# A change to a kernel

A Trainium2 kernel in raw Bass. Each change is traced through the code before it is run; then its result is given, and at the end why.

## The inputs

From the reference program:

~~~python
D_MODEL = 1024
BATCH = 1
SEQ = 256
DEPTH = 1
CHUNK = 64
Q_BLOCK = 128
RMS_EPS = 1e-6
ROPE_THETA = 10000.0
MAX_STREAM_OFFSET_CHUNKS = 512
DA_HEADS = 8
DA_HEAD_DIM = 64
DA_QK_WIDTH = DA_HEADS * 2 * DA_HEAD_DIM
DA_V_DIM = 2 * DA_HEAD_DIM
DA_V_WIDTH = DA_HEADS * DA_V_DIM
MLA_HEADS = 8
MLA_Q_RANK = 384
MLA_KV_RANK = 256
MLA_NOPE_DIM = 128
MLA_ROPE_DIM = 64
MLA_V_DIM = 128
MLA_QK_DIM = MLA_NOPE_DIM + MLA_ROPE_DIM
MLA_V_WIDTH = MLA_HEADS * MLA_V_DIM
IN_SPLITS = (DA_QK_WIDTH, DA_QK_WIDTH, DA_V_WIDTH, MLA_Q_RANK, MLA_KV_RANK, MLA_ROPE_DIM,
             D_MODEL, D_MODEL)
IN_COLS = sum(IN_SPLITS)
D_FF = ((8 * D_MODEL // 3 + 255) // 256) * 256
RET_HEADS = 8
RET_QK_DIM = 64
RET_V_DIM = 128
DSA_HEADS = 8
DSA_HEAD_DIM = 64
DSA_KV_LATENT = 128
IDX_HEADS = 8
IDX_DIM = 64
IDX_TOPK = 256
N_BUCKETS = 32
MAX_DISTANCE = 128
N_GROUPS = 4
EXPERTS_PER_GROUP = 4
N_EXPERTS = N_GROUPS * EXPERTS_PER_GROUP
EXPERT_FF = 256
EXPERT_TOPK = 2
MOE_BLOCK = 4096
def setup_inputs(seed=0):
    out = dict(first_inputs(seed))
    for name, value in second_inputs(seed + 1).items():
        if name != "x":
            out[name + "_2"] = value
    return out
def setup_inputs(seed=0):
    import zlib
    import numpy as np
    out = dict(_drawn_inputs(seed))
    spreads = {}
    factors = {'q_a_norm': 6.802,
     'kv_a_norm': 4.676,
     'b_ada_2': 8.0,
     'norm_mix_g_2': 5.597,
     'ret_gn_g_2': 8.0,
     'dsa_kv_norm_g_2': 8.0,
     'rel_bias_2': 6.849,
     'b_gate_2': 8.0,
     'norm_ffn_g_2': 5.275,
     'b_group_router_2': 8.0,
     'b_expert_router_2': 8.0}
    for name, (base, spread) in spreads.items():
        noise = np.random.default_rng([zlib.crc32(name.encode()), seed]).standard_normal(out[name].shape)
        drawn = base * np.exp(spread * noise) if base else spread * noise
        out[name] = __import__('jax').numpy.asarray(drawn.astype(out[name].dtype))
    for name, factor in factors.items():
        out[name] = (out[name] * factor).astype(out[name].dtype)
    return out
~~~

## The kernel

This version passes the check below. Parts that the changes do not touch are left out, as marked.

~~~python
from contextlib import ExitStack
import numpy as np
import concourse.bass as bass
from concourse import mybir
F32 = mybir.dt.float32
F32R = mybir.dt.float32r
I32 = mybir.dt.int32
ALU = mybir.AluOpType
ACT = mybir.ActivationFunctionType
AX = mybir.AxisListType
P = 128
D = 1024
S = 256
NT = S // P
DK = D // P
CHUNK = 64
HEADS = 8
W = 512
UK = 2
UW = UK * W
NSLOT = 4
# ... lines 22 to 35 left out
N_EXP = 16
GROUPS, PER_GROUP = 4, 4
# ... lines 38 to 44 left out
SC_W = P + S
# ... lines 46 to 69 left out
def shape_constants():
# ... lines 71 to 80 left out
    half = np.arange(32, dtype=np.float32)
# ... lines 82 to 118 left out
    for name, nk, engine in order:
# ... lines 120 to 130 left out
def plan_turns():
# ... lines 132 to 174 left out
    order += [(f"moe{e}", "dve") for e in range(N_EXP)]
    turns, count, names = {}, {"act": 0, "dve": 0}, []
    for number, (name, engine) in enumerate(order):
        count[engine] += 1
        turns[name] = (number, engine, count[engine])
        names.append(name)
    return turns, names
BLOCKS, BLOCK_NAMES, N_UNITS = plan_blocks()
# ... lines 183 to 190 stand in the diff
def gate_up_unit(p):
# ... lines 192 to 224 stand in the diff
    def __call__(self, instruction):
        self.mark(instruction)
# ... lines 227 to 230 left out
    def wait(self):
        self.engine.wait_ge(self.done, self.n)
def two_blocks(nc, ins, consts, one_hot_d, small_d, lambda_d, router_d, rel_rows, out):
    ctx = ExitStack()
    with ctx:
# ... lines 236 to 243 left out
        def sem(name):
            return ctx.enter_context(nc.semaphore(name))
# ... lines 246 to 249 left out
        a_hi = sb("a_hi", [P, DK, S], F32R)
        a_lo = sb("a_lo", [P, DK, S], F32R)
        b_hi = sb("b_hi", [P, 5, S], F32R)
        b_lo = sb("b_lo", [P, 5, S], F32R)
# ... lines 254 to 260 left out
        mix = sb("mix", [P, SC_W])
# ... lines 262 to 264 left out
        router_hi = sb("router_hi", [P, DK, 20], F32R)
        router_lo = sb("router_lo", [P, DK, 20], F32R)
# ... lines 267 to 273 left out
        bases = sb("bases", [P, 4], I32)
# ... lines 275 to 283 left out
        sco = psum("sco", [P, 2, W])
        ident = cst[:, C_ID:C_ID + P]
# ... lines 286 to 291 left out
        xn, _ = carve(0, NT, D)
# ... lines 293 to 311 left out
        n_small = len(SMALL)
        SP_W = n_small * P
        xn_lo, xn_hi = (arena_r[:, 2 * a * D:2 * (a + 1) * D].rearrange("p (t n) -> p t n", t=NT) for a in range(2))
        y_hi, y_lo = (arena_r[:, (2 + a) * D:(3 + a) * D] for a in range(2))
# ... lines 316 to 322 left out
        gates_p, slot_gate = arena[:, 5296:5328], arena[:, 5328:5344]
        y_slots = [lin[:, 1, :], turn[:, 1, :]]
# ... lines 325 to 335 left out
                         arena[:, 11776:13824].rearrange("p (s n) -> p s n", s=2))
        def hi_tiles(u, n=1):
# ... lines 338 to 344 stand in the diff
        hid, _ = carve(4608, NT, EW)
        y_bank = [[lin[:, 2, :], lin[:, 3, :]], [sco[:, 0, :], sco[:, 1, :]]]
        cols = {}
        for name, n in (("neg_half", 4), ("ms", 4), ("lam", 12), ("pos", 2), ("nmax", 8), ("rsum", 8), ("rinv", 8),
                        ("best", 8), ("bn", 12), ("route", 32), ("gates", 32), ("half_r", 2)):
            at = sum(cols[c][1] for c in cols)
            cols[name] = (at, n)
        ss_at = sum(n for _, n in cols.values())
# ... lines 353 to 357 left out
        for name, width, eps, n, tokens in JOBS:
# ... lines 359 to 379 left out
        used = sem("units_used")
        evac = {"act": sem("blocks_evacuated_by_act"), "dve": sem("blocks_evacuated_by_dve")}
        turned = sem("turn_bank_filled")
        freed = {"act": sem("turn_bank_freed_by_act"), "dve": sem("turn_bank_freed_by_dve")}
# ... lines 384 to 414 left out
        xn_ready = sem("normalised_rows_ready")
# ... lines 416 to 438 left out
        route_in = sem("router_exponents_wanted")
# ... lines 440 to 446 stand in the diff
        placed = sem("places_of_tokens_ready")
        rows_hi_ready = sem("rows_of_tokens_hi_ready")
        rows_lo_ready = sem("rows_of_tokens_lo_ready")
        gates_ready = sem("gates_in_order_ready")
        side_filled = sem("spare_bank_filled")
        side_hi = sem("spare_bank_hi_ready")
# ... lines 453 to 458 stand in the diff
        pool_step = sem("pool_step")
# ... lines 460 to 486 left out
        def _(sp):
# ... lines 488 to 504 left out
            def load_slice(u, e, down, shift=0):
                if not down:
                    for half in range(2):
                        for w in ("w_ffn_gate", "w_ffn_up"):
                            free_slot(u, shift)
                            src = k_tiles(w)[:, 4 * half:4 * half + 4, bass.ds(e * EW, EW)]
                            sp.dma_start(raw[:, u % NSLOT, :].rearrange("p (k n) -> p k n", k=4), src)\
                              .then_inc(landed[u % NSLOT], 16)
                            u += 1
                else:
                    for k in range(2):
                        free_slot(u, shift)
                        src = ins["w_ffn_down"][0, bass.ds(e * EW + k * P, P), :]
                        sp.dma_start(raw[:, u % NSLOT, :], src).then_inc(landed[u % NSLOT], 16)
# ... lines 519 to 534 left out
            def free_raw(u):
# ... lines 536 to 542 stand in the diff
            def load_gate_up(p, e):
                u = gate_up_unit(p)
                for half in range(2):
                    for w in ("w_exp_gate_2", "w_exp_up_2"):
                        free_raw(u)
                        src = ins[w][0, bass.ds(e, 1)].rearrange("e (k p) n -> p (e k) n", p=P)
                        sp.dma_start(raw_tiles(u)[:, 0, :].rearrange("p (k n) -> p k n", k=4),
                                     src[:, 4 * half:4 * half + 4, :]).then_inc(landed[RAW_AT[u][0]], 16)
                        u += 1
            def load_down(p, e):
                u = down_unit(p)
                for k in range(2):
                    free_raw(u)
                    src = ins["w_exp_down_2"][0, bass.ds(e, 1)].rearrange("e f n -> (e f) n")
                    sp.dma_start(raw_tiles(u)[:, 0, :], src[k * P:(k + 1) * P, :]).then_inc(landed[RAW_AT[u][0]], 16)
# ... lines 558 to 580 stand in the diff
            sp.dma_start(x[:, 1, :], ins["x"][0, P:S, :]).then_inc(x_in[1], 16)
            load("in0", parts=(1, 2, 3))
            load("in1")
            with sp.Fori(1, 3) as i:
                for j in range(2):
                    load("in0", i * (2 * W) + j * W, i * 8, BLOCKS["in0"][1] + 4 * j, True)
            def load_early(n):
                if n == 0:
                    sp.wait_ge(rows_used, 1)
                if n == 1:
                    sp.wait_ge(roped_qk, 1)
                if n >= 3:
                    sp.wait_ge(ada_done, n - 2)
# ... lines 594 to 602 left out
            sp.dma_start(rows[:, 1, :], row_source("ln_mix_post")).then_inc(rows_in[1], 16)
# ... lines 604 to 640 left out
        def _(pool):
# ... lines 642 to 663 left out
            def norm_job(name):
                number, at, width, eps, n, n_act, n_dve, tokens = jobs[name]
# ... lines 666 to 706 left out
            def ada_early(n):
                k, half = n % DK, n // DK
# ... lines 709 to 762 left out
            pool.wait_ge(copied, HEADS)
# ... lines 764 to 770 stand in the diff
                                       hi_tiles(u)[:, 0, :].bitcast(F32), ALU.subtract).then_inc(lo_pool, 1)
            norm_jobs("fin.0", "fin.1")
        @block.scalar
        def _(act):
            split_at = [0]
# ... lines 776 to 782 stand in the diff
                    return
                s = u % NSLOT
                act.wait_ge(landed[s], 16 * (u // NSLOT + 1) + shift * 4)
                if u >= NSLOT or looped:
                    act.wait_ge(used, u - NSLOT + 1 + shift)
                act.activation(w_hi[:, s, :], raw[:, s, :], ACT.Copy).then_inc(hi_ready, 1)
            def split_to(n):
                while split_at[0] < min(n, N_UNITS):
                    split(split_at[0])
                    split_at[0] += 1
# ... lines 793 to 1117 left out
            split_to(u_next)
            act.wait_ge(x_ready, 2 * NT + 1)
# ... lines 1120 to 1149 stand in the diff
                for name in SIDE.get((p, step), ()):
                    act.wait_ge(side_filled, SIDE_ORDER.index(name) + 1)
                    if name.startswith("gather"):
                        act.activation(xc_hi[:, int(name[6:]), :], turn[:, 1, 0:SP_W], ACT.Copy).then_inc(side_hi, 1)
                    elif name.startswith("spread"):
                        c = slice(int(name[6:]) * P, (int(name[6:]) + 1) * P)
                        act.activation(spread[:, :, c], turn[:, 1, 0:SP_W].rearrange("p (q n) -> p q n", q=n_small),
                                       ACT.Copy).then_inc(side_free, 1)
# ... lines 1158 to 1188 stand in the diff
        @block.vector
        def _(dve):
            split_at = [0]
# ... lines 1192 to 1198 stand in the diff
                                          hi_tiles(u)[:, 0, :].bitcast(F32), ALU.subtract).then_inc(lo_ready, 1)
                    return
                s = u % NSLOT
                dve.wait_ge(hi_ready, u + 1 + shift)
                dve.tensor_tensor(w_lo[:, s, :], raw[:, s, :], w_hi[:, s, :].bitcast(F32), ALU.subtract)\
                   .then_inc(lo_ready, 1)
            def split_to(n):
                while split_at[0] < min(n, N_UNITS):
                    split(split_at[0])
                    split_at[0] += 1
# ... lines 1209 to 1216 left out
            def evacuate(name):
                number, u0, units, _, _ = BLOCKS[name]
                dve.wait_ge(used, u0 + units)
# ... lines 1220 to 1230 left out
                elif kind in ("pa", "ro"):
                    gate = gate1 if kind == "pa" else gate2
# ... lines 1233 to 1238 left out
                elif kind in ("pb", "do"):
                    gate = gate1 if kind == "pb" else gate2
# ... lines 1241 to 1701 left out
            dve.wait_ge(freed["act"], TURNS["ad9"][2])
# ... lines 1703 to 1707 left out
            dve.wait_ge(evac["dve"], BLOCKS["xo0"][4])
            dve.wait_ge(first_rows, 5)
            for t in range(NT):
                if t == 1:
# ... lines 1712 to 1714 left out
                    dve.wait_ge(used, u_next)
# ... lines 1716 to 1718 left out
                modulated("v", t, mod[:, 3 * D:4 * D])
# ... lines 1720 to 1725 stand in the diff
                return bass.AP(v.tensor, v.offset, [v.ap[0], v.ap[1], [0, n]])
# ... lines 1727 to 1731 left out
            dve.wait_ge(routed, 2)
# ... lines 1733 to 1742 left out
            dve.tensor_tensor(per(route_x, 4), gl, over(top, 4), ALU.subtract).then_inc(route_in, 1)
# ... lines 1744 to 1756 left out
            dve.wait_ge(routed, 3)
# ... lines 1758 to 1766 left out
            dve.tensor_copy(bases[:, :], choice[:, 0:4]).then_inc(bases_ready, 1)
            first_of(per(r_oh, 16), cst[:, C_W16:C_W16 + 16], 16, m)
            step(dve.scalar_tensor_tensor(out=r_em, in0=r_oh, scalar=2 * NEG, in1=r_em, op0=ALU.mult, op1=ALU.add))
            step(dve.tensor_reduce(v2, per(r_em, 16), AX.X, ALU.max))
# ... lines 1771 to 1777 stand in the diff
            step.mark(dve.tensor_scalar(w1, route_y, 1.0, None, ALU.add))
# ... lines 1779 to 1782 left out
            step.mark(dve.tensor_tensor(per(r_oh, 16), per(r_oh, 16), over(w1, 16), ALU.mult))
# ... lines 1784 to 1809 stand in the diff
                for name in SIDE.get((p, step_name), ()):
                    if name.startswith("gather"):
                        k = int(name[6:])
                        dve.wait_ge(side_hi, k + 1)
                        dve.tensor_tensor(xc_lo[:, k, :], turn[:, 1, 0:SP_W], xc_hi[:, k, :].bitcast(F32),
                                          ALU.subtract).then_inc(side_free, 1)
            expert_hidden(0)
            dve.tensor_copy(member[:, 8:16], sco[:, 1, 68:76]).then_inc(dve_step, 1)
# ... lines 1818 to 1822 left out
            step(dve.tensor_tensor(sel, by_row[:, :, 0:3], by_row[:, :, 1:4], ALU.subtract))
            step(dve.tensor_tensor(sel, sel, bass.AP(is_large.tensor, is_large.offset,
                                                     [is_large.ap[0], [0, 2 * NT], [1, n_small]]), ALU.mult))
            step(dve.tensor_tensor(sel, sel, by_row[:, :, 1:4], ALU.add))
            expert_lo(0)
            for t in range(NT):
                for q in range(n_small):
# ... lines 1830 to 1835 stand in the diff
                n = terms[0][2]
                out = gate_out[:, :, first:first + n]
                for a, (at, scalar, _) in enumerate(terms):
# ... lines 1839 to 1847 left out
            by_choice_of(5, [(5, pick(7), 3), (1, pick(4), 3)])
# ... lines 1849 to 1883 stand in the diff
                weighted(t, y_bank[t], mod[:, 5 * D:6 * D])
                step.wait()
                dve.tensor_tensor(x[:, t, :], x[:, t, :], xn[:, t, :], ALU.add).then_inc(x_ready, 1)
            dve.wait_ge(x_ready, 4 * NT)
            dve.wait_ge(rows_in[1], 32)
            for t in range(NT):
                wait_norm(f"fin.{t}")
                dve.scalar_tensor_tensor(out=xn[:, t, :], in0=x[:, t, :], scalar=rstd("fin", t), in1=rows[:, 1, :],
                                         op0=ALU.mult, op1=ALU.mult).then_inc(xn_ready, 1)
        @block.tensor
        def _(pe):
            turn_at = [0]
            unit_at = [0]
            def three(dst, l_hi, l_lo, r_hi, r_lo, start, stop):
                pe.matmul(dst, l_hi, r_hi, start=start, stop=False)
                pe.matmul(dst, l_hi, r_lo, start=False, stop=False)
                return pe.matmul(dst, l_lo, r_hi, start=False, stop=stop)
            def bank_free(name):
                number = BLOCKS[name][0]
                if number >= 2:
                    before = BLOCKS[BLOCK_NAMES[number - 2]]
                    pe.wait_ge(evac[before[3]], before[4])
# ... lines 1906 to 1910 left out
            def product_unit(name, part, shift=0, first=None, tokens=(0, 1)):
# ... lines 1912 to 1918 left out
                wh = w_hi[:, u % NSLOT, :].rearrange("p (k n) -> p k n", k=UK)
                wl = w_lo[:, u % NSLOT, :].rearrange("p (k n) -> p k n", k=UK)
                for k in range(min(UK, nk_all - part * UK)):
                    kt = part * UK + k
# ... lines 1923 to 1956 left out
            def block_loop(first, pairs, label, rows_count):
                number, u0, units, engine, count = BLOCKS[first]
# ... lines 1959 to 1969 left out
            def turn_bank(name):
# ... lines 1971 to 1973 left out
                if number >= 2:
                    _, engine, count = TURNS[TURN_NAMES[number - 2]]
# ... lines 1976 to 1997 left out
            def pairs_freed(name):
                _, engine, count = TURNS[name]
                pe.wait_ge(freed[engine], count)
# ... lines 2001 to 2110 left out
            def mlp(name, label, n, rows_label, count):
# ... lines 2112 to 2125 left out
                def first_gate_up(u):
                    for t in range(NT):
                        for half in range(2):
# ... lines 2129 to 2131 left out
                            for k in range(4):
                                kt = 4 * half + k
# ... lines 2134 to 2141 left out
                def last_down(e, u):
                    pe.wait_ge(freed["dve"], freed0 + e)
                    pe.wait_ge(lo_ready, u + 2)
                    for t in range(NT):
                        c = slice(t * P, (t + 1) * P)
                        for k in range(2):
                            s = (u + k) % NSLOT
                            for n_ in range(2):
                                wc = slice(n_ * W, (n_ + 1) * W)
                                i = three(y_bank[t][n_], b_hi[:, k, c], b_lo[:, k, c], w_hi[:, s, wc], w_lo[:, s, wc],
                                          False, k == 1)
                            if t == 1:
                                i.then_inc(used, 1)
                        if t == 0:
                            i.then_inc(first_rows, 1)
# ... lines 2157 to 2163 left out
                def down(e, u, first=False, shift=0, shift_e=0):
                    pe.wait_ge(freed["dve"], freed0 + e + shift_e)
                    for k in range(2):
                        pe.wait_ge(lo_ready, u + k + 1 + shift)
                        s = (u + k) % NSLOT
                        for n_ in range(2):
                            wc = slice(n_ * W, (n_ + 1) * W)
# ... lines 2171 to 2256 left out
            for i in range(HEADS + 2):
# ... lines 2258 to 2260 left out
                if i < HEADS:
# ... lines 2262 to 2264 left out
                    scores(sco[:, i % 2, :], idq_t[r, 4 + i // 2, :], idk_t[r, S:2 * S]).then_inc(scored, 1)
# ... lines 2266 to 2271 left out
                if i >= 2:
                    h = i - 2
                    pe.wait_ge(freed["act"], TURNS[f"dsp{h}"][2])
                    weigh(f"dso{h}", probs_t[:, h % 2, :], [dv[:, t, :] for t in range(NT)], 64)
            pe.wait_ge(freed["dve"], TURNS["dso7"][2])
            turn_rows("de", lambda t, k: col(zz[:, t, DQ:DQ + W], k), 4)
            pairs_freed("de.1")
# ... lines 2279 to 2281 left out
            block_by_rows("xo0", "mh", 3 * NT + 1, gate2, merged)
            block_by_rows("xo1")
# ... lines 2284 to 2302 stand in the diff
                    first, second = member[:, 0:GROUPS], member[:, GROUPS:2 * GROUPS]
                    pe.matmul(sco[:, 1, 64:68], every, first, start=True, stop=False)
                    pe.matmul(sco[:, 1, 64:68], every, second, start=False, stop=True)
                    pe.matmul(sco[:, 1, 68:72], before, first, start=True, stop=True)
                    pe.matmul(sco[:, 1, 72:76], every, first, start=True, stop=False)
                    pe.matmul(sco[:, 1, 72:76], before, second, start=False, stop=True).then_inc(routed, 1)
            def units_ready(u, n):
                for engine, ready in (("dve", lo_ready), ("pool", lo_pool)):
                    counts = [LO_BY[v][1] for v in range(u, u + n) if LO_BY[v][0] == engine]
                    if counts:
                        pe.wait_ge(ready, max(counts))
            def gate_up_products(t, hi, lo, u, half, k):
                kt = 4 * half + k
                rh, rl = (v[:, :, k * EW:(k + 1) * EW] for v in (hi_tiles(u + 2 * half, 2), lo_tiles(u + 2 * half, 2)))
                return three(lin[:, t, :].rearrange("p (a n) -> p a n", a=2), hi, lo, rh, rl, kt == 0, kt == DK - 1)
            def expert_first():
# ... lines 2319 to 2324 stand in the diff
                        for k in range(4):
# ... lines 2326 to 2331 stand in the diff
                            i.then_inc(used, 2)
            def side(p, step):
                for name in SIDE.get((p, step), ()):
                    n = SIDE_ORDER.index(name)
                    if n:
                        pe.wait_ge(side_free, n)
                    b = turn[:, 1, :]
                    if name.startswith("gather"):
                        k = int(name[6:])
# ... lines 2341 to 2346 stand in the diff
                            i = pe.matmul(b[:, 0:SP_W], xn_lo[:, t, c], to, start=False, stop=t == NT - 1)
                    elif name.startswith("spread"):
                        t = int(name[6:])
                        for q in range(n_small):
# ... lines 2351 to 2358 stand in the diff
                            for t in range(NT):
                                g = gates_p[:, N_EXP * t + members[0]:N_EXP * t + members[-1] + 1]
                                i = pe.matmul(b[:, c], place[:, t, q * P:(q + 1) * P].bitcast(F32), g, start=t == 0,
                                              stop=t == NT - 1)
# ... lines 2363 to 2387 stand in the diff
                        i = pe.transpose(turn[:, 0, at:at + P], hid[:, t, k * P:(k + 1) * P], ident)
# ... lines 2389 to 2437 stand in the diff
            "w_gate_2", "b_gate_2", "w_o_2", "norm_ffn_g_2", "w_exp_gate_2", "w_exp_up_2", "w_exp_down_2",
# ... lines 2439 to 2465 left out
~~~

## The check

Each version is built for the chip and then run in the instruction-level simulator with its race detector on. The run must end, and the outputs must be finite and agree with the reference within bounds. A version can fail by a data race, a semaphore race, a deadlock, NaN or inf, wrong values, a read of memory that it has not written, or a refusal by the build. The simulator fills memory that was never written with NaN and refuses most reads of bytes that still belong to an earlier tile.

## Change 1, to the kernel above

~~~diff
--- before.py
+++ after.py
@@ -183,8 +183,8 @@
 TURNS, TURN_NAMES = plan_turns()
 DENSE = 5
 SMALL = [range(5, 8), range(8, 12), range(12, 16)]
+WORK = [0, 1, 2, *SMALL[0], *SMALL[1], 3, *SMALL[2], 4]
 U_MOE = BLOCKS["MOE"][1]
-U_RING = U_MOE + 6
 AHEAD = 6
 N_RAW = 12
 N_HI = 2 * NSLOT
@@ -192,33 +192,41 @@
     return U_MOE + (0, 6)[p] if p < 2 else U_MOE + 10 + 6 * (p - 2)
 def down_unit(p):
     return U_MOE + 4 if p == 0 else N_UNITS - 2 if p == N_EXP - 1 else gate_up_unit(p + 1) + 4
+def dense(p):
+    return WORK[p] < DENSE
 def small_group(p):
-    return next(q for q, members in enumerate(SMALL) if p in members)
+    return next((q for q, members in enumerate(SMALL) if WORK[p] in members), None)
+def opens_group(p):
+    return not dense(p) and WORK[p] == SMALL[small_group(p)][0]
+def closes_group(p):
+    return not dense(p) and WORK[p] == SMALL[small_group(p)][-1]
+def follows_group(p):
+    return p < N_EXP and dense(p) and p > 0 and closes_group(p - 1)
 def plan_slots():
-    ring_raw = [4, 5, 6, 7, 8, 9, 10, 11, 2, 3, 0, 1]
-    ring_hi = [2, 3, 6, 7, 0, 1, 4, 5]
+    by_pool = [u for q in range(N_EXP) if not dense(q) for u in (gate_up_unit(q) + 1, down_unit(q))]
     raw_at, hi_at, lo_by = [], [], []
     raw_last, raw_count, hi_last = {}, {}, {}
     count = {"dve": 0, "pool": 0}
     for u in range(N_UNITS):
-        ring = u >= U_RING
-        r = ring_raw[(u - U_RING) % N_RAW] if ring else u % NSLOT
-        h = ring_hi[(u - U_RING) % N_HI] if ring else u % NSLOT
+        ring = u >= U_MOE
+        r = (u - U_MOE) % N_RAW if ring else u % NSLOT
+        h = (u - U_MOE) % N_HI if ring else u % NSLOT
         raw_count[r] = raw_count.get(r, 0) + 1
         raw_at.append((r, raw_count[r], raw_last.get(r)))
         hi_at.append((h, hi_last.get(h)))
         raw_last[r] = hi_last[h] = u
         if not ring:
             hi_last[NSLOT + h] = u
-        engine = "pool" if u >= gate_up_unit(DENSE) and (u - U_RING) % 3 == 1 else "dve"
+        engine = "pool" if u in by_pool else "dve"
         count[engine] += 1
         lo_by.append((engine, count[engine]))
     return raw_at, hi_at, lo_by
 RAW_AT, HI_AT, LO_BY = plan_slots()
-SIDE = {(0, "down"): ["slot_gates", "gather0"], (0, "mid"): ["gather1"], (0, "gate_up"): ["gather2"],
-        (1, "mid"): ["gather3"], (1, "gate_up"): ["gather4"], (1, "down"): ["gather5"],
-        (2, "mid"): ["gather6"], (2, "gate_up"): ["gather7"], (2, "down"): ["spread0"], (3, "mid"): ["spread1"]}
-SIDE_ORDER = ["slot_gates"] + [f"gather{k}" for k in range(DK)] + ["spread0", "spread1"]
+SIDE = {(0, "down"): ["gather0"], (0, 1): ["gather1"], (0, 3): ["gather2"], (0, 5): ["gather3"],
+        (0, "gate_up"): ["gather4"], (1, 1): ["gather5"], (1, 3): ["gather6"], (1, 5): ["gather7"],
+        (1, "gate_up"): ["spread0"], (1, "down"): ["spread1", "slot_gates"]}
+SIDE_ORDER = [f"gather{k}" for k in range(DK)] + ["spread0", "spread1", "slot_gates"]
+assert SIDE_ORDER == [name for names in SIDE.values() for name in names]
 class Counted:
     def __init__(self, engine, done):
         self.engine, self.done, self.n = engine, done, 0
@@ -338,7 +346,7 @@
             h = HI_AT[u][0]
             return (w_hi if h < NSLOT else w_lo)[:, h % NSLOT:h % NSLOT + n, :]
         def lo_tiles(u, n=1):
-            if u < U_RING:
+            if u < U_MOE:
                 return w_lo[:, u % NSLOT:u % NSLOT + n, :]
             return slots(u, n, raw_r, rows_r, mod_r, arena_r[:, 11776:13824].rearrange("p (s n) -> p s n", s=2))
         act_s, _ = carve(4096, NT, EW)
@@ -440,7 +448,6 @@
         route_e = sem("router_exponentials_ready")
         first_rows = sem("sums_of_first_token_block")
         routed = sem("router_logits_ready")
-        routed_out = sem("router_logits_out")
         extra_in = sem("expert_constants_landed")
         grouped = sem("group_choice_ready")
         bases_ready = sem("first_experts_ready")
@@ -453,6 +460,7 @@
         side_free = sem("spare_bank_freed")
         slots_hi = sem("slot_sums_hi_ready")
         slots_lo = sem("slot_sums_lo_ready")
+        slots_done = sem("slot_sums_ready")
         y_done = sem("expert_sums_ready")
         dve_step = sem("dve_step")
         act_step = sem("act_step")
@@ -536,7 +544,7 @@
                 before = RAW_AT[u][2]
                 if before is None:
                     return
-                if before < U_RING:
+                if before < U_MOE:
                     sp.wait_ge(lo_ready, LO_BY[before][1])
                 else:
                     sp.wait_ge(used, before + 1)
@@ -558,23 +566,26 @@
                     u += 1
             def load_experts():
                 load_gate_up(0, 0)
+                sp.wait_ge(evac["dve"], BLOCKS["gt3"][4])
                 load_down(0, 0)
-                sp.wait_ge(evac["dve"], BLOCKS["gt3"][4])
                 sp.wait_ge(scored, 3 * HEADS)
                 sp.wait_ge(used, BLOCKS["xo1"][1])
                 sp.wait_ge(xn_ready, 4 * NT)
                 sp.wait_ge(bases_ready, 1)
                 why = "a first expert is one of a few constants"
-                base = [nc.values_load(bases[0:1, a:a + 1], [mybir.EngineType.SP], min_val=1, max_val=12,
-                                       skip_runtime_bounds_check_because=why) for a in range(4)]
-                experts = [0] + [base[0] + j for j in range(DENSE - 1)]
-                for q, members in enumerate(SMALL):
-                    experts += [base[1 + q] + j for j in range(len(members))]
-                load_gate_up(1, experts[1])
+                first = {}
+                def expert(p):
+                    q = small_group(p)
+                    a = 0 if q is None else 1 + q
+                    if a not in first:
+                        first[a] = nc.values_load(bases[0:1, a:a + 1], [mybir.EngineType.SP], min_val=1, max_val=12,
+                                                  skip_runtime_bounds_check_because=why)
+                    return first[a] + (WORK[p] - (1 if q is None else SMALL[q][0]))
+                load_gate_up(1, expert(1))
                 for p in range(1, N_EXP):
                     if p + 1 < N_EXP:
-                        load_gate_up(p + 1, experts[p + 1])
-                    load_down(p, experts[p])
+                        load_gate_up(p + 1, expert(p + 1))
+                    load_down(p, expert(p))
             sp.dma_start(x[:, 0, :], ins["x"][0, 0:P, :]).then_inc(x_in[0], 16)
             sp.dma_start(rows[:, 0, :], row_source("ln_mix_pre")).then_inc(rows_in[0], 16)
             load("in0", parts=(0,))
@@ -764,7 +775,7 @@
             pool.wait_ge(turned, TURNS["dsp7"][0] + 1)
             pool.dma_start(extra[:, 0:X_END], consts[:, C_END:C_END + X_END]).then_inc(extra_in, 16)
             norm_jobs("v.0", "v.1")
-            for u in range(U_RING, N_UNITS):
+            for u in range(U_MOE, N_UNITS):
                 if LO_BY[u][0] == "pool":
                     pool.wait_ge(hi_ready, u + 1)
                     pool.tensor_tensor(lo_tiles(u)[:, 0, :], raw_tiles(u)[:, 0, :],
@@ -776,7 +787,7 @@
             unit_at = [0]
             sq_at = [0]
             def split(u, shift=0, looped=False):
-                if u >= U_RING:
+                if u >= U_MOE:
                     act.wait_ge(landed[RAW_AT[u][0]], 16 * RAW_AT[u][1])
                     act.wait_ge(used, HI_AT[u][1] + 1)
                     act.activation(hi_tiles(u)[:, 0, :], raw_tiles(u)[:, 0, :], ACT.Copy).then_inc(hi_ready, 1)
@@ -1120,30 +1131,27 @@
             squares("v.0", [x[:, 0, :]])
             split_to(u_next + LEAD)
             rows_hi("v", 0)
-            split_to(u_next + 4)
+            split_to(u_next + 6)
+            act.wait_ge(xn_ready, 3 * NT + 1)
+            act.activation(xn_hi[:, 0, :], xn[:, 0, :], ACT.Copy).then_inc(rows_hi_ready, 1)
             act.wait_ge(x_ready, 2 * NT + 2)
             squares("v.1", [x[:, 1, :]])
             unit_at[0] = u_next
             rows_hi("v", 1)
             act.wait_ge(xn_ready, 4 * NT)
-            for t in range(NT):
-                act.activation(xn_hi[:, t, :], xn[:, t, :], ACT.Copy).then_inc(rows_hi_ready, 1)
-            act.wait_ge(routed, 1)
-            act.activation(mix[0:20, 0:S], sco[0:20, 0, 0:S], ACT.Copy).then_inc(routed_out, 1)
+            act.activation(xn_hi[:, 1, :], xn[:, 1, :], ACT.Copy).then_inc(rows_hi_ready, 1)
             act.wait_ge(route_in, 1)
             act.activation(route_x, route_x, ACT.Exp).then_inc(route_e, 1)
-            split_to(U_MOE + 5)
             act.wait_ge(route_in, 2)
             act.activation(route_y, route_y, ACT.Exp).then_inc(route_e, 1)
             act.activation(st("route", 30, 1), st("neg_half", 0, 1), ACT.Silu)
-            split_to(U_MOE + 6)
             def expert_silu(p):
                 act.wait_ge(used, gate_up_unit(p) + 4)
-                for t in range(NT if p < DENSE else 1):
+                for t in range(NT if dense(p) else 1):
                     act.activation(act_s[:, t, :], lin[:, t, 0:EW], ACT.Silu).then_inc(silud, 1)
             def expert_hi(p):
                 act.wait_ge(turned, TURNS[f"moe{p}"][0] + 1)
-                n = S if p < DENSE else P
+                n = S if dense(p) else P
                 act.activation(b_hi[:, 0:2, 0:n], turn[:, 0, 0:2 * n].rearrange("p (k n) -> p k n", k=2), ACT.Copy)\
                    .then_inc(turn_hi, 1)
             def side(p, step):
@@ -1158,31 +1166,42 @@
                     else:
                         act.activation(slot_gate[:, 0:N_EXP - DENSE], turn[:, 1, 0:N_EXP - DENSE], ACT.Copy)\
                            .then_inc(side_free, 1)
+            def slot_sums_hi(p):
+                if follows_group(p + 1):
+                    act.wait_ge(slots_done, sum(follows_group(a) for a in range(p + 2)))
+                else:
+                    act.wait_ge(used, down_unit(p) + 2)
+                for n in range(2):
+                    act.activation(y_hi[:, n * W:(n + 1) * W], y_slots[n], ACT.Copy).then_inc(slots_hi, 1)
+            u = gate_up_unit(1)
             expert_silu(0)
             expert_hi(0)
-            split_to(U_RING + 2)
+            split_to(u + 2)
             side(0, "down")
-            split_to(U_RING + AHEAD)
-            side(0, "mid")
-            split_to(U_RING + AHEAD + 2)
+            split_to(u + 4)
+            for kt in (1, 3, 5):
+                split_to(u + AHEAD - 1 + kt // 2)
+                side(0, kt)
+            split_to(u + AHEAD + 2)
             expert_silu(1)
             side(0, "gate_up")
-            split_to(U_RING + AHEAD + 4)
+            split_to(u + AHEAD + 4)
             for p in range(1, N_EXP):
                 u = gate_up_unit(p + 1) + AHEAD
                 expert_hi(p)
-                split_to(u + 2)
-                side(p, "mid")
+                for kt in (1, 3, 5):
+                    split_to(u + 1 + kt // 2)
+                    side(p, kt)
+                if closes_group(p) and follows_group(p + 1):
+                    slot_sums_hi(p)
                 split_to(u + 4)
                 if p + 1 < N_EXP:
                     expert_silu(p + 1)
                 side(p, "gate_up")
                 split_to(u + 6)
                 side(p, "down")
-                if p >= DENSE and p == SMALL[small_group(p)][-1]:
-                    act.wait_ge(used, down_unit(p) + 2)
-                    for n in range(2):
-                        act.activation(y_hi[:, n * W:(n + 1) * W], y_slots[n], ACT.Copy).then_inc(slots_hi, 1)
+                if closes_group(p) and not follows_group(p + 1):
+                    slot_sums_hi(p)
             for t in range(NT):
                 act.wait_ge(x_ready, 3 * NT + t + 1)
                 squares(f"fin.{t}", [x[:, t, :]])
@@ -1192,7 +1211,7 @@
             unit_at = [0]
             step = Counted(dve, dve_step)
             def split(u, shift=0):
-                if u >= U_RING:
+                if u >= U_MOE:
                     if LO_BY[u][0] == "dve":
                         dve.wait_ge(hi_ready, u + 1)
                         dve.tensor_tensor(lo_tiles(u)[:, 0, :], raw_tiles(u)[:, 0, :],
@@ -1720,6 +1739,11 @@
             unit_at[0] = u_next
             dve.nop().then_inc(evac["dve"], 1)
             rows_lo("v", 1)
+            split_to(u_next + 6)
+            for t in range(NT):
+                dve.wait_ge(rows_hi_ready, t + 1)
+                dve.tensor_tensor(xn_lo[:, t, :], xn[:, t, :], xn_hi[:, t, :].bitcast(F32), ALU.subtract)\
+                   .then_inc(rows_lo_ready, 1)
             def per(v, n):
                 return v.rearrange("p (t n) -> p t n", t=NT)
             def over(v, n):
@@ -1771,7 +1795,6 @@
             step(dve.tensor_tensor(per(r_em, 16), per(r_em, 16), over(v2, 16), ALU.is_equal))
             dve.tensor_tensor(route_y, v2, v1, ALU.subtract).then_inc(route_in, 1)
             first_of(per(r_em, 16), cst[:, C_W16:C_W16 + 16], 16, m)
-            split_to(U_MOE + 5)
             dve.wait_ge(route_e, 2)
             total, w1 = st("route", 10, 2), st("route", 12, 2)
             step.mark(dve.tensor_reduce(total, per(route_x, 4), AX.X, ALU.add))
@@ -1784,26 +1807,25 @@
             step.mark(dve.tensor_tensor(per(r_em, 16), per(r_em, 16), over(route_y, 16), ALU.mult))
             step.wait()
             step(dve.tensor_tensor(st("gates"), r_oh, r_em, ALU.add))
-            split_to(U_MOE + 6)
             silus = [2 * N_FFN]
             def expert_hidden(p):
-                tokens = NT if p < DENSE else 1
+                tokens = NT if dense(p) else 1
                 silus[0] += tokens
                 dve.wait_ge(silud, silus[0])
                 for t in range(tokens):
                     if p == 0:
                         gate = st("gates", N_EXP * t, 1)
-                    elif p < DENSE:
-                        gate = gates_p[:, N_EXP * t + p:N_EXP * t + p + 1]
+                    elif dense(p):
+                        gate = gates_p[:, N_EXP * t + WORK[p]:N_EXP * t + WORK[p] + 1]
                     else:
-                        gate = slot_gate[:, p - DENSE:p - DENSE + 1]
+                        gate = slot_gate[:, WORK[p] - DENSE:WORK[p] - DENSE + 1]
                     i = dve.scalar_tensor_tensor(out=hid[:, t, :], in0=act_s[:, t, :], scalar=gate,
                                                  in1=lin[:, t, EW:2 * EW], op0=ALU.mult, op1=ALU.mult)
                 i.then_inc(hid_ready, 1)
             def expert_lo(p):
                 turn_pairs[0] += 1
                 dve.wait_ge(turn_hi, turn_pairs[0])
-                n = S if p < DENSE else P
+                n = S if dense(p) else P
                 dve.tensor_tensor(b_lo[:, 0:2, 0:n], turn[:, 0, 0:2 * n].rearrange("p (k n) -> p k n", k=2),
                                   b_hi[:, 0:2, 0:n].bitcast(F32), ALU.subtract).then_inc(freed["dve"], 1)
             def side(p, step_name):
@@ -1830,6 +1852,8 @@
                     i = dve.tensor_scalar(place[:, t, q * P:(q + 1) * P], extra[:, X_COUNT:X_COUNT + P],
                                           sel[:, NT + t, q:q + 1], sel[:, t, q:q + 1], ALU.is_equal, ALU.mult)
             i.then_inc(placed, 1)
+            u = gate_up_unit(1)
+            split_to(u + 4)
             gate_in = per(st("gates"), N_EXP)
             gate_out = per(gates_p, N_EXP)
             def by_choice_of(first, terms):
@@ -1849,35 +1873,36 @@
             by_choice_of(8, [(8, pick(8), 4), (4, pick(5), 4)])
             by_choice_of(12, [(12, pick(9), 4), (8, pick(6), 4)])
             dve.nop().then_inc(gates_ready, 1)
-            dve.wait_ge(rows_hi_ready, NT)
-            for t in range(NT):
-                dve.tensor_tensor(xn_lo[:, t, :], xn[:, t, :], xn_hi[:, t, :].bitcast(F32), ALU.subtract)\
-                   .then_inc(rows_lo_ready, 1)
-            split_to(U_RING + 2)
+            def slot_sums_lo(p):
+                q = small_group(p)
+                for n in range(2):
+                    dve.wait_ge(slots_hi, 2 * q + n + 1)
+                    dve.tensor_tensor(y_lo[:, n * W:(n + 1) * W], y_slots[n],
+                                      y_hi[:, n * W:(n + 1) * W].bitcast(F32), ALU.subtract).then_inc(slots_lo, 1)
             side(0, "down")
-            split_to(U_RING + AHEAD)
-            side(0, "mid")
-            split_to(U_RING + AHEAD + 2)
+            for kt in (1, 3, 5):
+                split_to(u + AHEAD - 1 + kt // 2)
+                side(0, kt)
+            split_to(u + AHEAD + 2)
             expert_hidden(1)
             side(0, "gate_up")
-            split_to(U_RING + AHEAD + 4)
+            split_to(u + AHEAD + 4)
             for p in range(1, N_EXP):
                 u = gate_up_unit(p + 1) + AHEAD
                 expert_lo(p)
-                split_to(u + 2)
-                side(p, "mid")
+                for kt in (1, 3, 5):
+                    split_to(u + 1 + kt // 2)
+                    side(p, kt)
+                if closes_group(p) and follows_group(p + 1):
+                    slot_sums_lo(p)
                 split_to(u + 4)
                 if p + 1 < N_EXP:
                     expert_hidden(p + 1)
                 side(p, "gate_up")
                 split_to(u + 6)
                 side(p, "down")
-                if p >= DENSE and p == SMALL[small_group(p)][-1]:
-                    q = small_group(p)
-                    for n in range(2):
-                        dve.wait_ge(slots_hi, 2 * q + n + 1)
-                        dve.tensor_tensor(y_lo[:, n * W:(n + 1) * W], y_slots[n],
-                                          y_hi[:, n * W:(n + 1) * W].bitcast(F32), ALU.subtract).then_inc(slots_lo, 1)
+                if closes_group(p) and not follows_group(p + 1):
+                    slot_sums_lo(p)
             dve.wait_ge(freed["act"], TURNS["ad11"][2])
             for t in range(NT):
                 dve.wait_ge(y_done, t + 1)
@@ -2284,19 +2309,13 @@
             turn_first("v", 3 * NT + 1)
             pe.wait_ge(route_lo, 1)
             pe.wait_ge(copied, HEADS)
+            def route_block(t):
+                for k in range(DK):
+                    m = three(sco[:, 1, 20 * t:20 * t + 20], a_hi[:, k, t * P:(t + 1) * P], a_lo[:, k, t * P:(t + 1) * P],
+                              router_hi[:, k, :], router_lo[:, k, :], k == 0, k == DK - 1)
+                m.then_inc(routed, 1)
             def route(t, kt):
-                if (t, kt) == (0, DK - 1):
-                    pairs_freed("v.3")
-                    for k in range(DK):
-                        m = three(sco[0:20, 0, 0:S], router_hi[:, k, :], router_lo[:, k, :], a_hi[:, k, :],
-                                  a_lo[:, k, :], k == 0, k == DK - 1)
-                    m.then_inc(routed, 1)
-                if (t, kt) == (1, 1):
-                    pe.wait_ge(routed_out, 1)
-                    for b in range(NT):
-                        m = pe.transpose(sco[:, 1, b * 20:b * 20 + 20], mix[0:20, b * P:(b + 1) * P], ident[0:20, 0:20])
-                    m.then_inc(routed, 1)
-                if (t, kt) == (1, 5):
+                if (t, kt) == (1, 3):
                     pe.wait_ge(extra_in, 16)
                     pe.wait_ge(grouped, 1)
                     every, before = ones[:, :].broadcast_to([P, P]), extra[:, X_BEFORE:X_BEFORE + P]
@@ -2319,6 +2338,9 @@
                 u = gate_up_unit(0)
                 for t in range(NT):
                     c = slice(t * P, (t + 1) * P)
+                    if t == 1:
+                        pairs_freed("v.3")
+                        route_block(1)
                     for half in range(2):
                         pairs_freed(f"v.{2 * t + half}")
                         units_ready(u + 2 * half, 2)
@@ -2326,6 +2348,7 @@
                             kt = 4 * half + k
                             i = gate_up_products(t, a_hi[:, kt, c], a_lo[:, kt, c], u, half, k)
                             if (t, kt) == (0, 5):
+                                route_block(0)
                                 turn_second("v", 3 * NT + 1)
                             route(t, kt)
                         if t == 1:
@@ -2341,6 +2364,7 @@
                         c = slice(k * P, (k + 1) * P)
                         if k == 0:
                             pe.wait_ge(rows_lo_ready, NT)
+                            pe.wait_ge(placed, 1)
                         for t in range(NT):
                             to = place[:, t, :]
                             pe.matmul(b[:, 0:SP_W], xn_hi[:, t, c], to, start=t == 0, stop=False)
@@ -2351,8 +2375,6 @@
                             c = slice(q * P, (q + 1) * P)
                             i = pe.transpose(b[:, c], place[:, t, c].bitcast(F32), ident)
                     else:
-                        pairs_freed("v.3")
-                        pe.wait_ge(placed, 1)
                         pe.wait_ge(gates_ready, 1)
                         for q, members in enumerate(SMALL):
                             c = slice(members[0] - DENSE, members[-1] + 1 - DENSE)
@@ -2363,25 +2385,40 @@
                     i.then_inc(side_filled, 1)
             def expert_gate_up(p):
                 u = gate_up_unit(p)
+                q = small_group(p)
                 for half in range(2):
                     units_ready(u + 2 * half, 2)
                     for k in range(4):
                         kt = 4 * half + k
-                        if p < DENSE:
+                        if q is None:
                             for t in range(NT):
                                 c = slice(t * P, (t + 1) * P)
                                 i = gate_up_products(t, a_hi[:, kt, c], a_lo[:, kt, c], u, half, k)
                         else:
-                            q = small_group(p)
                             c = slice(q * P, (q + 1) * P)
                             i = gate_up_products(0, xc_hi[:, kt, c], xc_lo[:, kt, c], u, half, k)
-                    i.then_inc(used, 2)
-                    if half == 0:
-                        side(p - 1, "mid")
+                        if kt == 3 or kt == 7:
+                            i.then_inc(used, 2)
+                        side(p - 1, kt)
                 side(p - 1, "gate_up")
+            def gate_up_after_group(p):
+                u = gate_up_unit(p)
+                for t in range(NT):
+                    c = slice(t * P, (t + 1) * P)
+                    if t == 1:
+                        pe.wait_ge(slots_lo, 2 * small_group(p - 1) + 2)
+                    for half in range(2):
+                        units_ready(u + 2 * half, 2)
+                        if (t, half) == (0, 1):
+                            expert_down(p - 1)
+                        for k in range(4):
+                            kt = 4 * half + k
+                            i = gate_up_products(t, a_hi[:, kt, c], a_lo[:, kt, c], u, half, k)
+                        if t == 1:
+                            i.then_inc(used, 2 + 2 * half)
             def expert_turn(p):
                 pe.wait_ge(hid_ready, N_FFN + p + 1)
-                tokens = NT if p < DENSE else 1
+                tokens = NT if dense(p) else 1
                 for k in range(2):
                     for t in range(tokens):
                         at = (k * tokens + t) * P
@@ -2389,49 +2426,68 @@
                 i.then_inc(turned, 1)
             def expert_down(p):
                 u = down_unit(p)
+                q = small_group(p)
                 pe.wait_ge(freed["dve"], TURNS[f"moe{p}"][2])
                 for k in range(2):
                     units_ready(u + k, 1)
                     wh, wl = hi_tiles(u + k)[:, 0, :], lo_tiles(u + k)[:, 0, :]
                     for n in range(2):
                         wc = slice(n * W, (n + 1) * W)
-                        if p < DENSE:
+                        if q is None:
                             for t in range(NT):
                                 c = slice(t * P, (t + 1) * P)
                                 i = three(y_bank[t][n], b_hi[:, k, c], b_lo[:, k, c], wh[:, wc], wl[:, wc],
                                           p == 0 and k == 0, False)
                         else:
-                            members = SMALL[small_group(p)]
                             i = three(y_slots[n], b_hi[:, k, 0:P], b_lo[:, k, 0:P], wh[:, wc], wl[:, wc],
-                                      p == members[0] and k == 0, p == members[-1] and k == 1)
-                    i.then_inc(used, 1)
+                                      opens_group(p) and k == 0, closes_group(p) and k == 1)
+                    if not follows_group(p + 1):
+                        i.then_inc(used, 1)
+                    elif k == 1:
+                        i.then_inc(slots_done, 1)
+            def last_down(p):
+                u = down_unit(p)
+                pe.wait_ge(freed["dve"], TURNS[f"moe{p}"][2])
+                units_ready(u, 2)
+                for t in range(NT):
+                    c = slice(t * P, (t + 1) * P)
+                    for k in range(2):
+                        wh, wl = hi_tiles(u + k)[:, 0, :], lo_tiles(u + k)[:, 0, :]
+                        for n in range(2):
+                            wc = slice(n * W, (n + 1) * W)
+                            i = three(y_bank[t][n], b_hi[:, k, c], b_lo[:, k, c], wh[:, wc], wl[:, wc], False, k == 1)
+                    i.then_inc(y_done, 1)
             def spread_sums(q):
-                last = q == n_small - 1
                 for n in range(2):
                     pe.wait_ge(slots_lo, 2 * q + n + 1)
                     for t in range(NT):
                         to = spread[:, q, t * P:(t + 1) * P]
                         pe.matmul(y_bank[t][n], to, y_hi[:, n * W:(n + 1) * W], start=False, stop=False)
-                        i = pe.matmul(y_bank[t][n], to, y_lo[:, n * W:(n + 1) * W], start=False, stop=last)
-                        if last and n == 1:
-                            i.then_inc(y_done, 1)
+                        pe.matmul(y_bank[t][n], to, y_lo[:, n * W:(n + 1) * W], start=False, stop=False)
             banks_free("xo0")
             expert_first()
             expert_turn(0)
             expert_down(0)
             side(0, "down")
             expert_gate_up(1)
-            for p in range(1, N_EXP):
+            for p in range(1, N_EXP - 1):
+                if follows_group(p):
+                    spread_sums(small_group(p - 1))
                 expert_turn(p)
-                if p + 1 < N_EXP:
-                    expert_gate_up(p + 1)
-                if p == DENSE:
-                    pe.wait_ge(side_free, len(SIDE_ORDER))
-                if p > DENSE and p == SMALL[small_group(p)][0]:
-                    spread_sums(small_group(p) - 1)
+                if follows_group(p + 1):
+                    gate_up_after_group(p + 1)
+                    continue
+                expert_gate_up(p + 1)
+                if opens_group(p):
+                    if dense(p - 1):
+                        pe.wait_ge(side_free, len(SIDE_ORDER))
+                    else:
+                        spread_sums(small_group(p - 1))
                 expert_down(p)
                 side(p, "down")
             spread_sums(n_small - 1)
+            expert_turn(N_EXP - 1)
+            last_down(N_EXP - 1)
 _WEIGHTS = ["x", "positions", "w_in", "w_uq", "w_ukv", "w_proj_a", "w_proj_b", "w_o", "w_ffn_gate", "w_ffn_up",
             "w_ffn_down", "ln_mix_pre", "ln_mix_post", "ln_ffn_pre", "ln_ffn_post", "c_2", "w_ada_2", "b_ada_2",
             "norm_mix_g_2", "w_in_2", "ret_gn_g_2", "w_dsa_kv_up_2", "rel_bias_2", "w_ret_out_2", "w_dsa_out_2",
~~~

### Trace

1. The diff in order.
   - Constants: `WORK` = [0,1,2,5,6,7,8,9,10,11,3,12,13,14,15,4], with new predicates. The ring now starts at `U_MOE`, raw slots are taken mod 12 and hi slots mod 8. `SIDE` is reordered by `kt`.
   - `lo_tiles`: the ring bound moves to `U_MOE`.
   - Semaphores: `routed_out` goes, `slots_done` comes.
   - SP: the `gt3` wait moves ahead of `load_down(0, 0)`, and expert registers are loaded lazily.
   - Pool: the range starts at `U_MOE`.
   - ScalarE: `xn_hi` is written earlier, the router copy is removed, `slot_sums_hi` is added, and splits are spread over kt 1, 3, 5.
   - VectorE: `xn_lo` is written earlier, `slot_sums_lo` is added, and splits get the same spread.
   - TensorE: `route_block` is direct; `gate_up_after_group` and `last_down` are new; `used` is incremented differently for some units.

2. Unit numbers, with U = `U_MOE`. `gate_up_unit(p)` is U, U+6, U+10, U+16, and so on, giving U+58 for p = 10 and U+88 for p = 15. `down_unit(9)` is U+62. Pairs start at even offsets, so a two-tile hi view stays inside one of `w_hi` or `w_lo`: h is 0, 2, 4 or 6. This closes.

3. Does the first ring unit overwrite live hi tiles? `hi_last[NSLOT + h] = u` records each earlier unit for both halves. U+4 has h = 4 (`w_lo` slot 0), and its predecessor is the last earlier unit with u % 4 = 0. `act.wait_ge(used, HI_AT[u][1] + 1)` covers its readers. Closed. Raw slots 4 and 5 now receive `down(0)` after only the `gt3` wait. The definition of `slots` and the users of those bytes are in left-out lines, so this stays undecided.

4. Routing. `route_block(0)` runs at (0, 5), after `pairs_freed("v.1")`, and reads all eight k of token block 0. `route_block(1)` runs after `pairs_freed("v.3")`. Each signals `routed` once, so VectorE's waits for 2 and 3 keep their meaning. The outputs are 128 x 20 in `sco[:, 1, ...]`, while the open accumulation is in `lin[:, 0]`, another bank. By the Trainium skill's PSUM page, `first_mm` clears only its own 2 KiB bank, so the `lin` sum survives. The third routing step waits for `grouped`, before which VectorE has finished with the logits' group choice. Closed.

5. Early `xn_lo`. It occupies arena 0 to 2047, apparently the bytes of `xn`. VectorE writes it after `rows_lo("v", 1)`, which follows the transposes, and after `rows_hi_ready`. TensorE gathers wait for `rows_lo_ready` at NT and for `placed`. The printed readers are ordered. Where `squares` puts its output is left out.

6. Start of the expert pipeline on ScalarE, with u = U+6. `split_to(u + 2)`, then side gather0, then up to U+10. Unit U+9 has h = 1, predecessor U+1, and needs `used` >= U+2, which the first expert supplies. VectorE's `split_to(u + 4)` after `placed` needs `hi_ready` U+10. ScalarE reaches it once TensorE fills gather0, which needs only `placed` and `rows_lo_ready`. No cycle.

7. A normal middle trip, p = 1, with u = `gate_up_unit(2)` + 6 = U+16. kt = 1 splits U+16 (needs `used` >= U+9). kt = 3 splits U+17 (U+10). kt = 5 splits U+18, with h = 2 and predecessor U+10, so it needs `used` >= U+11. `expert_gate_up(2)` gives +2 at kt = 3, raising `used` from U+10 to U+12. This passes because half 0 signals before the wait matters.

8. The group end, p = 9. `WORK[9]` is 11, the last of `SMALL[1]`, and `WORK[10]` is 3, so `closes_group(9)` and `follows_group(10)` hold. Let G = U+58. Before this trip TensorE has done `expert_gate_up(9)` (G-6 to G-3) and `expert_down(8)` (G-2, G-1), so `used` stands at G. Next come `expert_turn(9)` and `gate_up_after_group(10)`.

9. What does TensorE signal there? For t = 0 the products carry no increment of `used`, because of `if t == 1: i.then_inc(used, 2 + 2 * half)`. At (0, 1) it calls `expert_down(9)`. There `if not follows_group(p + 1)` is false, so only `slots_done` is raised. Then t = 1 begins with `pe.wait_ge(slots_lo, 2 * small_group(p - 1) + 2)`, which is `slots_lo` >= 4. Until that passes, `used` stays at G.

10. Who raises `slots_lo` to 4? VectorE's `slot_sums_lo(9)` waits for `slots_hi` >= 3 and then 4. Those come only from ScalarE's `slot_sums_hi(9)`; group 0 gave 2.

11. Does ScalarE reach `slot_sums_hi(9)`? At p = 9, u = `gate_up_unit(10) + AHEAD` = G+6. The previous trip ended with `split_to(gate_up_unit(9) + 12)` = G+6, so G+6 is the next unit. The loop `for kt in (1, 3, 5): split_to(u + 1 + kt // 2)` runs first.
   - kt = 1: unit G+6, predecessor G-2, needs `used` >= G-1. It passes.
   - kt = 3: unit G+7, predecessor G-1, needs G. It passes.
   - kt = 5: `split_to(u + 3)` includes unit u+2 = G+8. With eight hi slots its predecessor is G, so it waits for `used` >= G+1.
   
   `slot_sums_hi(p)` stands after that loop.

12. Can another increment supply the missing count? `used` counts units consistently: `expert_first` gives 2+2, `expert_down(0)` gives 1+1, and each ordinary expert gives 2+2 and 1+1. After a group the 2 and 4 make up gate-up plus down, but only in t = 1. No other printed increment applies. The Trainium skill's PSUM page says the ScalarE queue is strict FIFO, so `slot_sums_hi(9)` cannot pass the blocked activation.

13. The cycle is closed. ScalarE waits for `used` >= G+1, TensorE waits for `slots_lo` >= 4 before producing it, and VectorE waits for `slots_hi` from ScalarE. VectorE's own `split_to(u + 3)` also needs `hi_ready` for G+8. p = 14 has the same shape but is not reached.

14. Weighing: the cycle depends on no timing. The undecided points in steps 3 and 5 rest on unseen lines, and nothing printed shows a race there. The expected first failure is a deadlock at the end of the second small group.

Verdict before the run: it deadlocks (chance of passing: 4 in 100).

### Result

The version deadlocked.

~~~text
DeadlockException: Deadlock detected!
simulate(): machine quiescent with 29 timeline(s) still parked — deadlock:
  core 0 I-1430: parked on SemWait { wait: SyncWait { sync_type: semaphore, id: 112, ant_name: Some("unit_hi_ready"), wait_mode: sem_ge_imm, wait_value: Some(292), wait_reg: None }, receive_overhead_ns: 35 }
  core 0 I-3046: parked on SemWait { wait: SyncWait { sync_type: semaphore, id: 115, ant_name: Some("units_used"), wait_mode: sem_ge_imm, wait_value: Some(279), wait_reg: None }, receive_overhead_ns: 8 }
[cut]
~~~

## Trying a fix

Steps 11 to 13 found it. With G = 278, ScalarE's `units_used` 279 is step 11's G+1; `unit_hi_ready` 292 is Pool's next unit, G+13. The rest is cut. Both slot-sum calls must precede their engine's kt 5 split; p = 14 has no third unit there.

~~~diff
--- before.py
+++ after.py
@@ -1191,8 +1191,8 @@
                 expert_hi(p)
                 for kt in (1, 3, 5):
+                    if kt == 5 and closes_group(p) and follows_group(p + 1):
+                        slot_sums_hi(p)
                     split_to(u + 1 + kt // 2)
                     side(p, kt)
-                if closes_group(p) and follows_group(p + 1):
-                    slot_sums_hi(p)
                 split_to(u + 4)
                 if p + 1 < N_EXP:
@@ -1892,8 +1892,8 @@
                 expert_lo(p)
                 for kt in (1, 3, 5):
+                    if kt == 5 and closes_group(p) and follows_group(p + 1):
+                        slot_sums_lo(p)
                     split_to(u + 1 + kt // 2)
                     side(p, kt)
-                if closes_group(p) and follows_group(p + 1):
-                    slot_sums_lo(p)
                 split_to(u + 4)
                 if p + 1 < N_EXP:
~~~

Before kt 5 the splits need `used` of at most G, which stands. `slots_done` then releases ScalarE and VectorE, `slots_lo` reaches 4, and TensorE's t = 1 products raise `used` to G+2 and G+6, enough for G+8 to G+11. No count changes. The risk lies behind the first fault: `used` now ends at U+94, and an unprinted wait for `N_UNITS`, likely the final row load if any, would hang. Unprinted slot lifetimes could also race. Chance of passing: 77 in 100.

The patched version passed the check.

The run confirms that the cycle is gone and that the new order brings no race or wrong value in the simulator; the patched version was not run on a chip. No wait for `N_UNITS` hung; that fear was a guess at left-out lines. The printed line for 279 names no engine, and SP's load of unit G+12 waits for the same count, so the patched run, and not that line alone, ties the hang to ScalarE's order. The patch cures the fault and keeps the change's new order of experts; unit G+8 could not be split before the slot sums anyway. Neither hunk was tested alone.

## Why change 1 failed

The rule is in the code: a wait must not precede, on one in-order queue, the work that its increment depends on. The Trainium skill's PSUM page gives the strict FIFO of ScalarE and VectorE. A chip would hang too (not run). In the passing kernel the groups came last, and, where another group followed, the next `expert_gate_up` raised `used` before TensorE waited for the closed group's slot sums.

The trace in hindsight. The trace's forecast was right, by the real cause. Steps 8 to 12 decided it, and recounted they hold.

Step 6 is false in "which needs only `placed` and `rows_lo_ready`": gather0 also stands behind `expert_down(0)` on TensorE, with its `freed["dve"]` and `units_ready` waits. Its conclusion of no cycle stands.

Steps 3 and 5 rested partly on left-out lines (`slots`, `squares`). The patched version keeps those lines and passes, which settles them for the simulator only.

Step 13 is false in "p = 14 has the same shape". `WORK` does put a dense expert after the group there, but sixteen experts of six units end at `gate_up_unit(15)` + 7, and `split_to` stops at `N_UNITS`. The kt = 5 trip then splits nothing, the last two units need `used` of at most `gate_up_unit(15)`, and no such cycle closes.

To carry over. When a change delays a progress semaphore's increments until another engine answers, list every wait which that engine, or an engine that its answer depends on, issues before the answer and which needs that semaphore, directly as in a slot reuse or through another engine as VectorE's `hi_ready` does. Compare each threshold with the count reached before the delay.
